# A change to a kernel

A Trainium2 kernel in raw Bass. Each change is traced through the code before it is run; then its result is given, and at the end why.

## The inputs

From the reference program:

~~~python
D_MODEL = 1024
BATCH = 1
SEQ = 512
DEPTH = 2
WINDOWS = (128, 512, 2048)
DILATIONS = (1, 4, 16)
N_GROUPS = 3
HEADS_PER_GROUP = 8
HEAD_DIM = 128
N_ATTN_HEADS = N_GROUPS * HEADS_PER_GROUP
ATTN_OUT_WIDTH = HEADS_PER_GROUP * HEAD_DIM
QKV_WIDTH = N_GROUPS * 3 * HEADS_PER_GROUP * HEAD_DIM
NUM_BUCKETS = 32
MAX_DISTANCE = 2048
LRU_WIDTH = D_MODEL
LRU_BLOCKS = 4
LRU_BLOCK_WIDTH = LRU_WIDTH // LRU_BLOCKS
LRU_CONV_WIDTH = 4
LRU_C = 8.0
D_FF = 3 * D_MODEL
FFN_CONV_WIDTH = 3
RMS_EPS = 1e-6
NEG_INF = -1e30
N_ATTN_LAYERS = (DEPTH + 1) // 2
N_LRU_LAYERS = DEPTH // 2
HEAD_DIM_2 = 64
Q_BLOCK = 128
ROPE_THETA = 10000.0
EPS = 1e-6
NSA_HEADS = 8
NSA_KV_GROUPS = 2
NSA_CMP_LEN = 32
NSA_CMP_STRIDE = 16
NSA_CMP_HIDDEN = 128
NSA_SEL_LEN = 64
NSA_SEL_TOPK = 16
NSA_WINDOW = 512
FORCE_SCORE = 1e9
NSA_WIDTH = NSA_HEADS * HEAD_DIM_2
NSA_KV_WIDTH = NSA_KV_GROUPS * HEAD_DIM_2
FOX_HEADS = 8
FOX_WIDTH = FOX_HEADS * HEAD_DIM_2
MEM_LEN = 256
MEM_HEADS = 4
N_BRANCH = 3
def setup_inputs(seed=0):
    out = dict(first_inputs(seed))
    for name, value in second_inputs(seed + 1).items():
        if name != "x":
            out[name + "_2"] = value
    return out
def setup_inputs(seed=0):
    import zlib
    import numpy as np
    out = dict(_drawn_inputs(seed))
    spreads = {}
    factors = {'lru_ga_b': 8.0,
     'lru_gx_b': 8.0,
     'mem_2': 2.729,
     'norm_g_2': 6.051,
     'mem_norm_g_2': 8.0,
     'nsa_q_norm_2': 8.0,
     'nsa_k_norm_2': 8.0,
     'cmp_pe_k_2': 8.0,
     'cmp_w1_k_2': 3.739,
     'cmp_w2_k_2': 3.663,
     'cmp_pe_v_2': 8.0,
     'fox_q_norm_2': 8.0,
     'fox_k_norm_2': 8.0,
     'mem_q_norm_2': 8.0,
     'mem_k_norm_2': 8.0}
    for name, (base, spread) in spreads.items():
        noise = np.random.default_rng([zlib.crc32(name.encode()), seed]).standard_normal(out[name].shape)
        drawn = base * np.exp(spread * noise) if base else spread * noise
        out[name] = __import__('jax').numpy.asarray(drawn.astype(out[name].dtype))
    for name, factor in factors.items():
        out[name] = (out[name] * factor).astype(out[name].dtype)
    return out
~~~

## The kernel

This version passes the check below. Parts that the changes do not touch are left out, as marked.

~~~python
from contextlib import ExitStack
import numpy as np
import concourse.bass as bass
from concourse import mybir
F32 = mybir.dt.float32
F32R = mybir.dt.float32r
BF16 = mybir.dt.bfloat16
I32 = mybir.dt.int32
ACT = mybir.ActivationFunctionType
ALU = mybir.AluOpType
AX_X = mybir.AxisListType.X
P = 128
T = 512
# ... lines 14 to 18 left out
SLOTS = 3
EPS = 1e-6
HEADS = 8
# ... lines 22 to 24 left out
HD = 64
# ... lines 26 to 28 left out
NC = T // CMP_S - 1
NCP = NC + 1
# ... lines 31 to 33 left out
K_COS, K_SIN, K_ROT, K_MASK, K_CMASK, K_HALF, K_SEL, K_PART = 0, T, 2 * T, 2 * T + P, 2 * T + 2 * P, 2 * T + 3 * P, 2 * T + 3 * P + 2, 2 * T + 3 * P + 10
CONST_COLS = K_PART + 3
F_ROW = 64
# ... lines 37 to 40 left out
class Signal:
    def __init__(self, sem):
        self.sem, self.n, self.value, self.counted, self.engine = sem, 0, {}, False, None
    def on(self, instruction, key=None, by=1):
        instruction.then_inc(self.sem, by)
        if not self.counted:
            assert self.engine in (None, instruction.name), "events of one semaphore come from one engine"
            self.engine = instruction.name
        self.n += by
        self.value[key] = self.n
        return self.sem, self.n
    def __getitem__(self, key):
        return self.sem, self.value[key] if self.counted else 1
class Signals:
    def __init__(self, nc, ctx):
        self.every = []
        def new(name):
            self.every.append(Signal(ctx.enter_context(nc.semaphore(name))))
            return self.every[-1]
        self.unit_loaded = [new(f"unit_loaded_{s}") for s in range(SLOTS)]
        self.gains_loaded, self.ident_loaded = new("gains_loaded"), new("ident_loaded")
        self.x_loaded = [new(f"x_loaded_{k}") for k in range(DC // 2)]
        self.lru_loaded, self.taps_loaded = new("lru_cols_loaded"), new("taps_loaded")
        self.bias_loaded = [new(f"bias_loaded_{s}") for s in range(2)]
# ... lines 65 to 70 stand in the diff
        self.logits_ready, self.turned = new("logits_ready"), new("turned")
        self.weighted, self.rows_turned = new("values_weighted"), new("rows_turned")
        self.rotated, self.compressed = new("rotated"), new("compressed")
        self.hi_done, self.squared = new("hi_done"), new("squared")
        self.wide_ready, self.bank_copied = new("factor_wide_ready"), new("bank_copied")
        self.exponentials, self.turned_out = new("exponentials_done"), new("turned_copied_out")
        self.rows_out, self.act_step = new("rows_copied_out"), new("function_applied")
        self.forget_biased = new("forget_biased")
        self.ones_set = new("ones_set")
        self.lo_done, self.factor_found = new("lo_done"), new("factor_found")
        self.evicted, self.residual_added = new("bank_evicted"), new("residual_added")
        self.squares_added, self.dve_step = new("squares_added"), new("vector_step_done")
        self.biased, self.maximum, self.normalized = new("logits_biased"), new("maximum_found"), new("rows_normalized")
        self.stored, self.roped = new("output_stored"), new("roped")
        self.prepared, self.gate_rows, self.short_turned_out = new("layer_prepared"), new("gate_rows_ready"), new("short_turned_copied_out")
        self.gated = new("output_gated")
        self.widened = new("factor_widened")
# ... lines 88 to 96 left out
class Area:
    def __init__(self, nc, at):
        self.nc, self.at = nc, at
    def take(self, name, shape, dt=F32):
        size = 2 if dt == BF16 else 4
        for n in shape[1:]:
            size *= n
        step = 512 if size >= 512 else 32
        self.at = -(-self.at // step) * step
        t = self.nc.alloc_sbuf_tensor_at(name, shape, dt, offset=self.at)
        self.at += -(-size // 32) * 32
        return t
# ... lines 109 to 116 left out
    def __init__(self, name, src, gain, hi, lo, sq, r, n_tiles=TT, banks=(7, 6), heads=False):
        self.name, self.src, self.gain, self.hi, self.lo, self.sq, self.r = name, src, gain, hi, lo, sq, r
# ... lines 119 to 123 left out
class Core:
# ... lines 125 to 139 left out
    def block_one(self, at):
# ... lines 141 to 143 left out
        self.hi, self.lo = a.take("in_hi", [P, DC, T], F32R), a.take("in_lo", [P, DC, T], F32R)
# ... lines 145 to 159 left out
        a = Area(self.nc, stage)
# ... lines 161 to 164 left out
        a = Area(self.nc, stage)
# ... lines 166 to 169 left out
    def block_two(self, at):
        right = Area(self.nc, 219648)
        self.kk = right.take("consts", [P, CONST_COLS])
        self.cols = right.take("both_layers_cols", [P, 2, LAYER_COLS])
        self.maskb, self.identb = right.take("mask_bf", [P, 2 * P], BF16), right.take("ident_bf", [P, P], BF16)
        right = Area(self.nc, 219648 + 4 * K_MASK)
        self.cmp_p = [right.take(f"cmp_p{j}", [P, P]) for j in range(2)]
        a = Area(self.nc, at)
# ... lines 178 to 180 left out
        self.o_lo = Area(self.nc, -(-a.at // 512) * 512).take("o_lo", [P, 12, T], F32R)
        self.o_all = a.take("o_all", [P, 12, T])
        flat = self.o_all[:, :, :].rearrange("p a b -> p (a b)")
        self.w1 = flat[:, 0:CMP_L * P]
        self.xw = flat[:, CMP_L * P:CMP_L * (P + 2 * NC)].rearrange("p (l n) -> p l n", l=CMP_L)
        inner = a.at
# ... lines 187 to 192 stand in the diff
        self.gate = a.take("gate_rows", [P, TT, 32])
        self.fox_base, self.fox_rhs = a.take("fox_base", [P, T], BF16), a.take("fox_rhs", [P, T], BF16)
        self.nsa_scale, self.nsa_minus = a.take("nsa_scale", [P, 8 * TT]), a.take("nsa_minus", [P, 8 * TT])
# ... lines 196 to 208 stand in the diff
        self.ep_rope = [a.take(f"ep_rope{j}", [P, T]) for j in range(2)]
        self.group_r = [a.take(f"group_r{j}", [P, 64]) for j in range(5)]
        self.group_root = a.take("group_root", [P, 64])
        self.hid_tanh = a.take("cmp_hidden_tanh", [P, 2 * NC])
        self.fw += [a.take(f"forget_work{j}", [P, T]) for j in (1, 2)]
        a.at = -(-a.at // 512) * 512
        self.ep_wide = [Area(self.nc, a.at).take("ep_wide0", [P, T]), Area(self.nc, ropes).take("ep_wide1", [P, T])]
# ... lines 216 to 218 left out
        self.parts = [a.take(f"fox_part{j}", [P, T], BF16) for j in range(3)]
# ... lines 220 to 222 left out
        assert a.at <= 195072, a.at
        a = Area(self.nc, 195072)
        self.ml, self.mh, self.mem = a.take("mem_lo", [P, DC, M], F32R), a.take("mem_hi", [P, DC, M], F32R), a.take("mem_in", [P, DC, M])
        a = Area(self.nc, 195072)
        self.z_sq = [a.take(f"z_square{j}", [P, T]) for j in range(DC)]
        a = Area(self.nc, 195072)
        self.fox_v, self.fox_k, self.fox_q = (a.take(n, [P, 4, T]) for n in ("fox_v", "fox_k", "fox_q"))
        a = Area(self.nc, 195072 + 2 * 4 * T * 4)
        fox_hi = a.take("fox_o_hi", [P, 4, T], F32R)
        a = Area(self.nc, -(-inner // 512) * 512)
        nsa_hi, mem_hi = a.take("nsa_o_hi", [P, 4, T], F32R), a.take("mem_o_hi", [P, 4, T], F32R)
        self.o_hi = [nsa_hi, fox_hi, mem_hi]
        a = Area(self.nc, work)
# ... lines 236 to 267 left out
    for layer in range(2):
# ... lines 269 to 272 left out
    for layer in range(2):
# ... lines 274 to 279 left out
def pe_unit(pe, c, key, jobs):
    assert c.order[c.u] == key, (c.order[c.u], key)
    hi, lo = c.w_hi[c.u % SLOTS], c.w_lo[c.u % SLOTS]
# ... lines 283 to 294 left out
def pe_project(pe, c, key, out, hi, lo, k0=0, start=True, stop=True):
    pe_unit(pe, c, key, [(out, [(k, hi[:, k0 + k, :], lo[:, k0 + k, :]) for k in range(DC)], start, stop)])
def pe_together(pe, c, keys, outs, hi, lo, hi_ready, lo_ready):
    first = c.u
    assert c.order[first:first + len(keys)] == keys
    for k in range(DC):
# ... lines 301 to 303 left out
        for u, out in enumerate(outs):
            if k == 0:
                pe.wait_ge(*c.s.unit_split[first + u])
# ... lines 307 to 368 left out
def dve_norm_chunk(dve, c, z, k):
    dve.wait_ge(*c.s.hi_done[z.name, k])
    c.s.lo_done.on(dve.scalar_tensor_tensor(z.lo[:, k, :], z.src[:, k, :], z.gain[:, k:k + 1], z.hi[:, k, :].bitcast(F32),
                                            ALU.mult, ALU.subtract), (z.name, k))
def dve_rsqrt(dve, c, r, ss, work, scale):
    m, a = work
    step = c.s.dve_step
# ... lines 376 to 380 left out
    for turn in range(3):
# ... lines 382 to 386 left out
        last = dve.scalar_tensor_tensor(r, a, 1.5, r, ALU.add, ALU.mult)
# ... lines 388 to 390 left out
def bank_columns(bank, first, n, rows=P):
# ... lines 392 to 442 left out
def pe_out(pe, c, name, keys, hi, lo, banks, pieces=1, ready=None, begun=0):
# ... lines 444 to 450 left out
def act_out(act, c, name, keys, banks, pieces=1):
    for n in range(DC):
        b = c.bank[banks[n % len(banks)]]
        act.wait_ge(*c.s.unit_multiplied[keys[n * pieces + pieces - 1]])
# ... lines 455 to 591 left out
def dve_softmax_one(dve, c, a, r):
    w, st, bias = c.logit[r % 2], c.stat[r % 2], c.bias[a % 2]
    dve.wait_ge(*c.s.logits_ready[a, r])
# ... lines 595 to 598 left out
    dve_step = c.s.dve_step
# ... lines 600 to 614 left out
def dve_finish_one(dve, c, a):
    dve.wait_ge(*c.s.hi_done["attn_o", a])
# ... lines 617 to 623 left out
        for j, (kind, g) in enumerate(KINDS):
# ... lines 625 to 658 left out
    c.s.act_step.on(act.activation(e, e, ACT.Exp, scale=-1.0), name)
def dve_log_sigmoid(dve, c, out, v, w, name, key):
    e, z2, p = w
    step = c.s.dve_step
# ... lines 663 to 697 left out
    c.s.prepared.on(dve.tensor_scalar(c.half_bias[:, :, :], c.lru[:, 0:64].rearrange("p (n k) -> p k n", k=8)[:, 5:7, :], 0.5, None, ALU.mult), "halves")
# ... lines 699 to 714 left out
def act_ffn(act, c, layer, z, post):
    act_norm_start(act, c, z, lambda k: post_added(c, post, k))
    for n in range(FC):
        s = n % 2
        for half, buf in ((0, c.cg[s]), (1, c.cv[s])):
            w = c.taps[:, 8 * FC * layer + 8 * n + 4 * half:8 * FC * layer + 8 * n + 4 * half + 4]
            act.wait_ge(*c.s.evicted["up", layer, n, half])
            if half == 0 and n >= 2:
                act.wait_ge(*c.s.lo_done["hid", layer, n - 2])
# ... lines 724 to 729 left out
    if layer == 1:
        act.wait_ge(*c.s.lo_done["hid", layer, FC - 1])
# ... lines 732 to 747 left out
def dve_hidden_lo(dve, c, layer, n):
    dve.wait_ge(*c.s.hi_done["hid", layer, n])
    c.s.lo_done.on(dve.tensor_tensor(c.hid_lo[:, n, :], c.cv[n % 2][:, :], c.hid_hi[:, n, :].bitcast(F32), ALU.subtract), ("hid", layer, n))
def dve_ffn(dve, c, layer, z, post, post_gain):
# ... lines 752 to 766 left out
    if layer == 1:
        dve.wait_ge(*c.s.consts_loaded["cols", 1])
# ... lines 769 to 774 left out
def pe_lru(pe, c, z, post):
    pe_post_begin(pe, c, post)
    pe_norm_start(pe, c, z, [("lru_in", n) for n in range(3)])
    for key in LRU_ORDER:
        kind, n = key
# ... lines 780 to 787 left out
        else:
            pe.wait_ge(*c.s.lo_done["lru", 2 * n + 1, "conv"])
# ... lines 790 to 831 left out
def act_lru(act, c, z, post):
    act_norm_start(act, c, z, lambda k: post_added(c, post, k))
    act.wait_ge(*c.s.prepared["halves"])
# ... lines 835 to 862 left out
    raw, w, step = c.bank[LRU_BANKS[n % 4]], c.lru[:, 8 * n:8 * n + 8], c.s.dve_step
# ... lines 864 to 873 left out
def dve_lru_parts(dve, c, n):
    dve.wait_ge(*c.s.hi_done["lru", n, "conv"])
    c.s.lo_done.on(dve.tensor_tensor(c.sl[:, n, :], c.xb[:, n, :], c.sh[:, n, :].bitcast(F32), ALU.subtract), ("lru", n, "conv"))
def dve_lru_root(dve, c, ch):
    step = c.s.dve_step
# ... lines 879 to 889 left out
    step = c.s.dve_step
# ... lines 891 to 898 left out
def dve_lru_out(dve, c, ch):
    dve.wait_ge(*c.s.hi_done["lru", ch, "out"])
# ... lines 901 to 932 left out
    def __init__(self, m, kind, dst, gain=None, heads=2, memory=False):
        self.m, self.kind, self.dst, self.gain, self.heads, self.memory = m, kind, dst, gain, heads, memory
        self.n = M if memory else T
        self.tiles = self.n // P
        self.turn, self.group, self.at = 0, None, None
class Group:
    def __init__(self, c, which, every, col):
# ... lines 940 to 944 left out
        for i, s in enumerate(self.of):
            s.group, s.at = self, i * self.w
def slots(c):
    out = [("key", c.kc[0][:, :]), ("value", c.kc[1][:, :]), ("gates", None)]
    out += [("k", c.sel_k[0][:, :], G_SEL_K), ("k", c.win_k[0][:, :], G_WIN_K)]
    out += [("q", c.nsa_q[:, n, :], G_NSA_Q) for n in range(4)]
# ... lines 951 to 961 left out
    out = [Slot(m, *s) for m, s in enumerate(out)]
    for i, s in enumerate([s for s in out if s.kind in ("q", "k")]):
        s.turn = i
    for i, s in enumerate([s for s in out if s.kind == "rows"]):
        s.turn = i
    groups = [Group(c, which, out, 64 * i) for i, which in
              enumerate(([3, 4, 5, 6, 7, 8], [11, 12, 14, 15], [13, 16, 19, 22], [23, 24, 25, 26], [27, 28, 29, 30]))]
# ... lines 969 to 974 stand in the diff
    if s and s.kind in ("q", "k"):
        yield "sums", s
    if m in groups:
# ... lines 978 to 983 stand in the diff
        yield "turn", s
    if m == 4:
        yield "gates", every[2]
def two_turns_back(every, s):
    kinds = ("rows",) if s.kind == "rows" else ("q", "k")
    return [x for x in every if x.kind in kinds and x.turn == s.turn - 2][0]
# ... lines 990 to 992 left out
def pe_projections(pe, c, layer):
    z, zm = c.layer_norm(layer), c.memory_norm(layer)
    every, groups = slots(c)
# ... lines 996 to 998 left out
    for m in range(SLOTS_TWO + 1):
        if m < SLOTS_TWO:
            s = every[m]
            if m >= 3:
                pe_free(pe, c, m % 4)
                if m == 11:
                    pe.wait_ge(*c.s.lo_done[zm.name, DC - 1])
                    pe.wait_ge(*c.s.wide_ready[zm.name])
                hi, lo = (zm.hi, zm.lo) if s.memory else (z.hi, z.lo)
                pe_project(pe, c, ("z", layer, m), c.bank[m % 4][:, 0:s.n], hi, lo)
            c.free[m % 4] = c.s.squared["ep", layer, m] if s.kind in ("q", "k") else c.s.evicted["z", layer, m]
        for what, s in later(every, groups, m):
            pe_later(pe, c, layer, what, s)
# ... lines 1012 to 1015 left out
def pe_later(pe, c, layer, what, s):
# ... lines 1017 to 1046 left out
    elif what == "gates":
# ... lines 1048 to 1053 left out
def act_projections(act, c, layer):
    z, zm = c.layer_norm(layer), c.memory_norm(layer)
    every, groups = slots(c)
# ... lines 1057 to 1064 left out
    for m in range(SLOTS_TWO + 1):
        for what, s in later(every, groups, m):
            if what == "turn":
                act.wait_ge(*c.s.rows_turned[layer, s.m])
# ... lines 1069 to 1074 stand in the diff
            next(memory, None)
        if m == 9:
            act.wait_ge(*c.s.forget_biased[layer])
# ... lines 1078 to 1083 stand in the diff
        act.wait_ge(*c.s.factor_spread["ep", layer, s.m - 2])
    r = s.group.r[:, s.at:s.at + s.group.w]
    c.s.widened.on(act.activation(c.ep_wide[s.m % 2][:, :].rearrange("p (h d) -> p h d", d=HD), r.unsqueeze(2).to_broadcast([P, 2 * s.tiles, HD]), ACT.Copy), (layer, s.m))
def act_epilogue(act, c, layer, s, every):
    bank = c.bank[s.m % 4]
    if s.kind in ("q", "k"):
        act.wait_ge(*c.s.unit_multiplied["z", layer, s.m])
        gain = c.cols[:, layer, C_GAINS + s.gain:C_GAINS + s.gain + 1]
        c.s.bank_copied.on(act.activation(s.dst, bank[:, 0:s.n], ACT.Copy, scale=gain), ("z", layer, s.m))
        if s.turn >= 2:
            act.wait_ge(*c.s.tokens_summed["ep", layer, two_turns_back(every, s).m])
        c.s.squared.on(act.activation(c.ep_sq[s.turn % 2][:, 0:s.n], bank[:, 0:s.n], ACT.Square), ("ep", layer, s.m))
    elif s.kind == "gates":
# ... lines 1097 to 1100 left out
def dve_projections(dve, c, layer):
    z, zm = c.layer_norm(layer), c.memory_norm(layer)
    every, groups = slots(c)
    compressed, memory, forget = dve_compressed(dve, c, layer), dve_memory(dve, c, layer, zm), dve_forget(dve, c, layer)
    if layer == 0:
        dve_norm_start(dve, c, z, ("down", 1), c.gain(3, 1))
    else:
        dve_norm_factor(dve, c, z)
        dve.wait_ge(*c.s.wide_ready[z.name])
# ... lines 1110 to 1115 stand in the diff
            dve.memset(c.hid[:, :, NC:NCP], 0.0)
            c.s.dve_step.on(dve.memset(c.xw[:, :, :], 0.0), ("blank", layer))
        if m == 8:
            dve_forget_blank(dve, c)
# ... lines 1120 to 1123 left out
        if m < SLOTS_TWO:
            dve_epilogue(dve, c, layer, every[m], every, zm if every[m].memory else z)
# ... lines 1126 to 1130 left out
def dve_forget_blank(dve, c):
    dve.memset(c.fox_base[:, :], 0.0)
    d = c.s.dve_step.on(dve.memset(c.fox_rhs[:, :], 0.0))
    dve.wait_ge(*d)
    dve.memset(c.fox_base[F_ROW:F_ROW + 32, :], 1.0)
    c.s.dve_step.on(dve.memset(c.fox_rhs[F_ROW + 32:P, :], 1.0))
def dve_epilogue(dve, c, layer, s, every, z):
    bank = c.bank[s.m % 4]
    if s.kind in ("q", "k"):
        return
    dve.wait_ge(*c.s.unit_multiplied["z", layer, s.m])
    if s.kind == "rows":
        if s.turn >= 2:
            dve.wait_ge(*c.s.rows_turned[layer, two_turns_back(every, s).m])
        last = dve.tensor_tensor(c.ep_vt[s.turn % 2][:, 0:s.n], bank[:, 0:s.n], z.wide, ALU.mult)
    elif s.kind == "gates":
        dve.tensor_tensor(c.gs[0:32, :], bank[0:32, :], z.wide[0:32, :], ALU.mult)
        last = dve.tensor_tensor(c.fr[F_ROW:P, :], bank[F_ROW:P, :], z.wide[F_ROW:P, :], ALU.mult)
    else:
        last = dve.tensor_tensor(s.dst, bank[:, :], z.wide, ALU.mult)
    c.s.evicted.on(last, ("z", layer, s.m))
def dve_later(dve, c, layer, what, s, z):
    if what == "factors":
        dve_group_factors(dve, c, layer, s, z)
    elif what == "spread":
        dve.wait_ge(*c.s.factor_spread["ep", layer, s.m])
        dve.wait_ge(*c.s.bank_copied["z", layer, s.m])
        c.s.stored.on(dve.tensor_tensor(s.dst, s.dst, c.bank[6][:, 0:s.n], ALU.mult), ("ep", layer, s.m))
    elif what == "rope":
# ... lines 1160 to 1176 stand in the diff
def dve_group_factors(dve, c, layer, g, z):
    step, count = c.s.dve_step, len(g.of)
    dve.wait_ge(*c.s.tokens_summed["ep", layer, g.last])
# ... lines 1180 to 1186 left out
    d = step.on(dve.tensor_scalar(m, m, EPS, None, ALU.add))
# ... lines 1188 to 1190 left out
    d = step.on(dve.tensor_scalar(r.bitcast(I32), a.bitcast(I32), -1.0, float(0x5F3759DF), ALU.mult, ALU.add))
    for _ in range(3):
# ... lines 1193 to 1197 left out
        d = step.on(dve.scalar_tensor_tensor(r, a, 1.5, r, ALU.add, ALU.mult))
    dve.wait_ge(*d)
    c.s.factor_found.on(dve.tensor_tensor(split(g.r), split(r), f, ALU.mult), ("ep", layer, g.last))
    if g.last in (8, 22):
        name, scale, minus, first, by = {8: ("nsa_scale", c.nsa_scale, c.nsa_minus, 2, HD ** -0.5), 22: ("mem_scale", c.mem_scale, c.mem_minus, 0, P ** -0.5)}[g.last]
        dve.scalar_tensor_tensor(split(scale[:, :]), split(r)[:, first:, :], by, f[:, first:, :], ALU.mult, ALU.mult)
        step.on(dve.scalar_tensor_tensor(split(minus[:, :]), split(r)[:, first:, :], -by, f[:, first:, :], ALU.mult, ALU.mult), (name, layer))
# ... lines 1205 to 1218 left out
    _, layer = z.name
# ... lines 1220 to 1273 left out
def act_compress(act, c, layer, which):
    yield
    act.wait_ge(*c.s.compressed[layer, which])
    if which:
        act.wait_ge(*c.s.compressed[layer, "keys"])
# ... lines 1279 to 1285 left out
def act_compressed(act, c, layer):
# ... lines 1287 to 1290 left out
    act.wait_ge(*c.s.compressed[layer, "keys"])
# ... lines 1292 to 1305 left out
def dve_compress(dve, c, layer, which):
# ... lines 1307 to 1310 left out
    else:
        dve.wait_ge(*c.s.roped[layer, 0])
# ... lines 1313 to 1344 left out
def dve_forget(dve, c, layer):
    k, w, parts, step = c.kk, c.fw, c.parts, c.s.dve_step
    lo, hi, top = slice(F_ROW, P), slice(F_ROW + 32, P), slice(F_ROW, F_ROW + 32)
    raw, rest, acc = c.fr, w[1], w[2]
    dve.wait_ge(*c.s.forget_biased[layer])
    yield from dve_log_sigmoid(dve, c, raw[lo, :], raw[lo, :], [a[lo, :] for a in w], ("forget", layer), ("log_f", layer))
    dve.wait_ge(*step["log_f", layer])
    d = step.on(dve.memset(w[0][lo, :], 1.0))
    yield
    dve.wait_ge(*d)
    d = step.on(dve.tensor_tensor_scan(rest[lo, :], w[0][lo, :], raw[lo, :], 0.0, ALU.mult, ALU.add))
    yield
    dve.wait_ge(*d)
    d = step.on(dve.tensor_scalar(rest[lo, :], rest[lo, :], 8.0, None, ALU.mult))
    yield
    for j in range(3):
        dve.wait_ge(*d)
        d = step.on(dve.tensor_copy(parts[j][lo, :], rest[lo, :]))
        yield
        if j < 2:
            dve.wait_ge(*d)
            d = step.on(dve.tensor_tensor(rest[lo, :], rest[lo, :], parts[j][lo, :], ALU.subtract))
            yield
    dve.wait_ge(*d)
    d = step.on(dve.tensor_scalar(acc[lo, :], parts[0][lo, :], k[lo, K_PART:K_PART + 1], None, ALU.mult))
    yield
    for j in (1, 2):
        dve.wait_ge(*d)
        d = step.on(dve.scalar_tensor_tensor(acc[lo, :], parts[j][lo, :], k[lo, K_PART + j:K_PART + j + 1], acc[lo, :], ALU.mult, ALU.add))
        yield
    dve.wait_ge(*d)
    step.on(dve.tensor_scalar(c.fox_rhs[top, :], acc[top, :], -1.0, None, ALU.mult))
    yield
# ... lines 1378 to 1386 stand in the diff
        self.q = slice(i * P, i * P + P)
        self.keys, self.width = {"cmp": P, "mem": M}.get(kind, (i + 1) * P), P if kind in ("cmp", "mem") else HD
        self.which = {"cmp": 0, "sel": 1, "win": 2}.get(kind)
        self.heads, self.tiles = 2 if kind == "cmp" else 1, self.keys // P
        self.index = self.t = None
def tasks_of(layer):
    def tile(n, i):
        out = [Task(layer, n, i, 0, "cmp")] + [Task(layer, n, i, j, kind) for j in range(2) for kind in ("sel", "win")]
        return out + [Task(layer, n, i, j, "fox") for j in range(2)] + [Task(layer, n, i, 0, "mem")]
    out = []
    for n in range(4):
        for a, b in ((0, 3), (1, 2)):
            for pair in zip(tile(n, a), tile(n, b)):
                out += pair
# ... lines 1401 to 1407 stand in the diff
SILU_DVE = [{max(step + 3, STAGE + 3): j for step, j in g.items()} for g in GATES]
BACK = {5: 0, 7: 1, 9: 2}
BACK_HI, BACK_LO = {6: 0, 8: 1, 10: 2}, {7: 0, 9: 1, 11: 2}
TAIL_MERGE = {TASKS: (0, 1), TASKS + 1: (1, 2), TASKS + 2: (2, 0), TASKS + 3: (3, 3), TASKS + 4: (4, 4)}
STEPS = TASKS + 12
def values_of(c, t):
# ... lines 1414 to 1418 left out
    if t.kind == "fox":
        return [c.fox_v[:, s, n * P + j * HD:n * P + (j + 1) * HD] for s in range(t.i + 1)]
    return [(c.sel_v if t.kind == "sel" else c.win_v)[:, s, j * HD:(j + 1) * HD] for s in range(t.i + 1)]
def probabilities(c, t):
    return c.cmp_p[t.index % 2] if t.kind == "cmp" else c.at_p[t.index % 3]
def pe_attend(pe, c, layer):
    z, tasks = c.layer_norm(layer), tasks_of(layer)
    pe.wait_ge(*c.s.roped[layer, 8])
    pe.wait_ge(*c.s.stored["cmp", layer])
    for now in range(STEPS):
        if now < TASKS:
            pe_logits(pe, c, tasks[now])
        if 0 <= now - 2 < TASKS:
            pe_turn(pe, c, tasks[now - 2])
        if 0 <= now - 4 < TASKS:
            pe_output(pe, c, tasks[now - 4])
        n, step = divmod(now, CHUNK)
        if n < 4 and step in GATES[n]:
# ... lines 1437 to 1439 left out
            c.free[7] = c.s.evicted["silu", layer, u]
        if n and step in BACK:
            pe_back(pe, c, layer, n - 1, BACK[step], 6 if now == TASKS + 7 else 7)
        if now in TAIL_MERGE:
            j, b = TAIL_MERGE[now]
            pe_merge_unit(pe, c, layer, z, 0, j)
        if now == TASKS + 7:
# ... lines 1447 to 1454 left out
def pe_logits(pe, c, t):
    b, q, i, j, last = c.bank[t.index % 3], t.q, t.i, t.j, slice(t.i * P, (t.i + 1) * P)
    pe_free(pe, c, t.index % 3)
    c.free[t.index % 3] = c.s.exponentials[t.t]
    if t.kind == "cmp":
        mask = c.maskb[:, P + NCP * i:P + NCP * (i + 1)].unsqueeze(1).to_broadcast([P, 2, NCP])
        out = b[:, 0:2 * NCP].rearrange("p (g n) -> p g n", n=NCP)
        pe.matmul(out, c.nsa_q[:, t.n, q], c.cmp_k[:, :, :], start=True, stop=False)
        m = pe.matmul(out, c.identb[:, :], mask, start=False, stop=True)
    elif t.kind == "mem":
        m = pe.matmul(b[:, 0:M], c.mem_q[:, t.n, q], c.mem_k[:, t.n, :], start=True, stop=True)
    elif t.kind == "fox":
        pe.wait_ge(*c.s.stored["ep", t.layer, 24 + 2 * t.n])
# ... lines 1468 to 1478 stand in the diff
    u = 3 + t.index % 2
    b, p = c.bank[u], probabilities(c, t)
    pe.wait_ge(*c.s.exponentials[t.t])
    pe_free(pe, c, u)
# ... lines 1483 to 1486 left out
def pe_output(pe, c, t):
    u = 5 + t.index % 2
    o, pt, values = c.bank[u][:, 0:t.width], c.at_pt[t.index % 3], values_of(c, t)
    if t.index == 0:
# ... lines 1491 to 1495 left out
    for s, v in enumerate(values):
# ... lines 1497 to 1499 left out
def act_attend(act, c, layer):
    tasks = tasks_of(layer)
    for now in range(STEPS):
        if 0 <= now - 2 < TASKS:
            t = tasks[now - 2]
            act.wait_ge(*c.s.turned[t.t])
            if t.index >= 3:
                act.wait_ge(*c.s.weighted[t.t - 3])
            c.s.turned_out.on(act.activation(c.at_pt[t.index % 3][:, 0:t.keys], c.bank[3 + t.index % 2][:, 0:t.keys], ACT.Copy), t.t)
        if now < TASKS:
            t = tasks[now]
            st = c.at_st[t.index % 6]
            act.wait_ge(*c.s.maximum[t.t])
            if t.index >= 3:
                act.wait_ge(*c.s.turned[t.t - 3])
            if t.index < 2:
                act.wait_ge(*c.s.prepared["cmp_blank"])
            for h in range(t.heads):
                keys = slice(NCP * h, NCP * h + NC) if t.kind == "cmp" else slice(0, t.keys)
                m = act.activation(probabilities(c, t)[:, keys], c.bank[t.index % 3][:, keys], ACT.Exp,
# ... lines 1520 to 1525 stand in the diff
            act_silu(act, c, layer, n, SILU_ACT[n][step])
        if n and step in BACK_HI:
            j = BACK_HI[step]
            act.wait_ge(*c.s.gated["back", layer, n - 1, j])
            c.s.hi_done.on(act.activation(c.o_hi[j][:, n - 1, :], c.o_all[:, n - 1 + 4 * j, :], ACT.Copy), ("back", layer, n - 1, j))
def act_stage(act, c, layer, n, tasks):
    if n:
        act.wait_ge(*c.s.logits_ready[tasks[CHUNK * n - 3].t])
# ... lines 1534 to 1536 left out
    for j in range(2):
        h = slice(j * HD, (j + 1) * HD)
        d = act.activation(c.fq[j][h, :], c.fox_q[h, n, :], ACT.Copy)
    c.s.act_step.on(d, ("staged", layer, n))
def act_silu(act, c, layer, n, j):
    act.wait_ge(*c.s.evicted["silu", layer, 3 * n + j])
    act.wait_ge(*c.s.act_step["staged", layer, n])
    if j:
        act.wait_ge(*c.s.dve_step["silu", layer, n, j - 1])
    c.s.act_step.on(act.activation(c.fox_q[:, n, :], c.o_all[:, n + 4 * j, :], ACT.Tanh), ("silu", layer, n, j))
def exp_scale(c, t, h):
    if t.kind == "fox":
        return HD ** -0.5
# ... lines 1550 to 1556 left out
def dve_attend(dve, c, layer):
    z, step, tasks = c.layer_norm(layer), c.s.dve_step, tasks_of(layer)
# ... lines 1559 to 1562 left out
    for now in range(STEPS):
        if 0 <= now - 5 < TASKS:
            dve_store(dve, c, tasks[now - 5])
        if now < TASKS:
            t = tasks[now]
            st = c.at_st[t.index % 6]
            dve.wait_ge(*c.s.logits_ready[t.t])
            if t.t >= 6:
                dve.wait_ge(*c.s.stored[t.t - 6])
            bank = c.bank[t.index % 3]
            logits = bank[:, 0:2 * NCP].rearrange("p (g n) -> p g n", n=NCP)[:, :, 0:NC] if t.kind == "cmp" else bank[:, 0:t.keys]
            dmax = step.on(dve.reduce_max(st[:, 0:t.heads], logits, AX_X))
        if 0 <= now - 1 < TASKS:
            a = tasks[now - 1]
            sa = c.at_st[a.index % 6]
# ... lines 1578 to 1582 left out
        if now < TASKS:
# ... lines 1584 to 1589 left out
        if 0 <= now - 1 < TASKS:
# ... lines 1591 to 1593 left out
                dve.wait_ge(*d)
                step.on(dve.tensor_tensor(sa[:, 10:12], sa[:, 8:10], c.gate[:, a.i, 3 * a.n:3 * a.n + 13:12], ALU.mult), ("factor", a.t))
            elif a.which is not None:
                dve.wait_ge(*d)
# ... lines 1598 to 1603 stand in the diff
            dve_silu(dve, c, layer, n, SILU_DVE[n][r])
        if n and r in BACK_LO:
            dve_back_lo(dve, c, layer, n - 1, BACK_LO[r])
        if n and r in BACK:
            dve_back(dve, c, layer, n - 1, BACK[r], 6 if now == TASKS + 7 else 7)
def dve_silu_half(dve, c, layer, z, n, j):
    dve.wait_ge(*c.s.unit_multiplied["silu", layer, 3 * n + j])
    c.s.evicted.on(dve.scalar_tensor_tensor(c.o_all[:, n + 4 * j, :], c.bank[7][:, :], 0.5, z.wide, ALU.mult, ALU.mult), ("silu", layer, 3 * n + j))
def dve_silu(dve, c, layer, n, j):
    o = c.o_all[:, n + 4 * j, :]
    dve.wait_ge(*c.s.act_step["silu", layer, n, j])
    c.s.dve_step.on(dve.scalar_tensor_tensor(o, c.fox_q[:, n, :], 1.0, o, ALU.add, ALU.mult), ("silu", layer, n, j))
def dve_back(dve, c, layer, n, j, b):
    o = c.o_all[:, n + 4 * j, :]
    dve.wait_ge(*c.s.rows_turned["back", layer, n, j])
    dve.wait_ge(*c.s.dve_step["silu", layer, n, j])
    c.s.gated.on(dve.tensor_tensor(o, c.bank[b][:, :], o, ALU.mult), ("back", layer, n, j))
def dve_back_lo(dve, c, layer, n, j):
    dve.wait_ge(*c.s.hi_done["back", layer, n, j])
    c.s.lo_done.on(dve.tensor_tensor(c.o_lo[:, n + 4 * j, :], c.o_all[:, n + 4 * j, :], c.o_hi[j][:, n, :].bitcast(F32), ALU.subtract), ("back", layer, n, j))
def dve_store(dve, c, t):
    st, o = c.at_st[t.index % 6], c.bank[5 + t.index % 2][:, 0:t.width]
    kind = {"fox": 1, "mem": 2}.get(t.kind, 0)
    out = c.o_rows[t.n % 2][kind][:, t.i, t.j * HD:t.j * HD + t.width]
# ... lines 1628 to 1632 left out
    if t.kind in ("sel", "win"):
# ... lines 1634 to 1648 left out
def pe_merge(pe, c, layer):
    z = c.layer_norm(layer)
    for i in range(4):
# ... lines 1652 to 1654 left out
        for br in range(3):
            banks = [(6 + 2 * br + e) % 8 for e in range(2)]
            pe.wait_ge(*c.s.lo_done["back", layer, 3, br])
# ... lines 1658 to 1661 left out
            for e, b in enumerate(banks):
# ... lines 1663 to 1667 left out
    pieces = pe_together(pe, c, [("w_out", layer, n) for n in range(2)], [c.bank[b][:, :] for b in W_OUT_BANKS[0:2]], c.uh, c.ul,
                         lambda k: ready(c.s.hi_done, k), lambda k: ready(c.s.lo_done, k))
# ... lines 1670 to 1678 left out
def act_merge(act, c, layer):
    for i in range(4):
# ... lines 1681 to 1683 left out
        for e in range(2):
            act.wait_ge(*c.s.dve_step["sum", layer, i, e])
            c.s.hi_done.on(act.activation(c.uh[:, 2 * i + e, :], c.g[3 * e][:, :], ACT.Copy), ("merge", layer, i, e))
    if layer == 0:
# ... lines 1688 to 1693 stand in the diff
    else:
        for k in range(1, DC, 2):
            act.wait_ge(*c.s.residual_added["w_out", 1, k])
            c.s.out_stored.on(act.dma_start(c.t["out"][:, (k - 1) * T:(k + 1) * T], c.x[:, k - 1:k + 1, :].rearrange("p a b -> p (a b)")), k, 16)
        act.wait_ge(*c.s.out_stored[DC - 1])
def dve_merge(dve, c, layer):
    z, g, step = c.layer_norm(layer), [b[:, :] for b in c.g], c.s.dve_step
    for i in range(4):
        for j in range(6):
            dve.wait_ge(*c.s.unit_multiplied["merge", layer, i, j])
            if i:
                dve.wait_ge(*(c.s.lo_done["merge", layer, i - 1, j // 3] if j % 3 == 0 else step["add", layer, i - 1, j]))
            c.s.evicted.on(dve.tensor_tensor(g[j], c.bank[j][:, :], z.wide, ALU.mult), ("merge", layer, i, j))
        for br in range(3):
            for e in range(2):
# ... lines 1709 to 1712 left out
                if br:
                    dve.wait_ge(*d)
                    d = step.on(dve.tensor_tensor(g[3 * e], g[3 * e], g[j], ALU.add), ("add", layer, i, j))
                step.value["sum", layer, i, e] = d[1]
        for e in range(2):
            dve.wait_ge(*c.s.hi_done["merge", layer, i, e])
            c.s.lo_done.on(dve.tensor_tensor(c.ul[:, 2 * i + e, :], g[3 * e], c.uh[:, 2 * i + e, :].bitcast(F32), ALU.subtract), ("merge", layer, i, e))
# ... lines 1720 to 1739 left out
    for layer in range(2):
# ... lines 1741 to 1743 left out
def act_program(act, c):
# ... lines 1745 to 1758 left out
    act.wait_ge(*c.s.consts_loaded["cols", 1])
    for layer in range(2):
# ... lines 1761 to 1773 left out
    for layer in range(2):
# ... lines 1775 to 1777 left out
def pool_program(pool, c):
    begins = {("up", 0, 0, 0): "attn_out", ("lru_in", 0): ("down", 0), ("up", 1, 0, 0): "lru_out", ("z", 0, 0): ("down", 1)}
    post = {c.order.index(key) + SLOTS - 1: name for key, name in begins.items()}
    for u in range(len(c.order)):
# ... lines 1782 to 1785 left out
        d = c.s.unit_hi.on(pool.tensor_scalar(c.w_hi[s][:, :], c.w_raw[s][:, :], 1.0, 0.0, ALU.mult, ALU.add))
        pool.wait_ge(*d)
        for quarter in range(4):
            w = slice(quarter * D // 4, (quarter + 1) * D // 4)
            last = pool.tensor_tensor(c.w_lo[s][:, w], c.w_raw[s][:, w], c.w_hi[s][:, w].bitcast(F32), ALU.subtract)
# ... lines 1791 to 1798 stand in the diff
        c.s.unit_loaded[s].on(sp.dma_start(c.w_raw[s][:, :], c.t["units"][u]), u, 16)
def build(nc, t, out):
    with ExitStack() as ctx:
        c = Core(nc, ctx, {**t, "out": out})
        c.order = unit_order()
        counting = [Counting(name) for name in ("SyncE", "GpSimd", "TensorE", "ScalarE", "VectorE")]
        for engines in (counting, [nc.sync, nc.gpsimd, nc.tensor, nc.scalar, nc.vector]):
            for program, engine in zip((sp_program, pool_program, pe_program, act_program, dve_program), engines):
                program(engine, c)
            for signal in c.s.every:
# ... lines 1809 to 1815 left out
def _bias_rows(rel_bias):
    u = np.arange(P)
    out = np.empty((HEADS, P, DIL * T + 2 * P), np.float32)
    def put(lo, m, valid, dil, g):
        rows = rel_bias[_bucket(np.clip(m, 0, P) * dil)]
        for h in range(HEADS):
            out[h, :, lo:lo + m.shape[1]] = np.where(valid, rows[:, :, g * HEADS + h], np.float32(NEG))
# ... lines 1823 to 1837 left out
def _layout_one(i):
    f = {k: np.asarray(v) for k, v in i.items()}
    qkv = _units(f["attn_w_qkv"][0]).reshape(GROUPS, 3, HEADS, P, D)
    order = [(2, 0), (2, 1), (2, 2), (0, 0), (1, 0), (0, 1), (1, 1), (0, 2), (1, 2)]
    parts = [qkv[g, kind, h][None] for h in range(HEADS) for kind, g in order]
# ... lines 1843 to 1857 left out
    for layer in range(2):
# ... lines 1859 to 1868 left out
def _layout_two(i):
# ... lines 1870 to 1872 left out
    parts, cols, w1 = [], [], []
    for layer in range(2):
# ... lines 1875 to 1886 left out
        silu = np.stack([_units(w[:, 1304:1816][:, pair]), _units(w[:, 3360:3872]), _units(w[:, 4384:4896])])
# ... lines 1888 to 1890 left out
        fb = np.zeros(P, np.float32)
# ... lines 1892 to 1918 left out
    halves = np.stack([p < HD, p >= HD], axis=1)
    inside = (p >= F_ROW) & (p % 32 < 24)
    sel = np.stack([inside & (p % 8 == h) for h in range(8)], axis=1)
    part = np.stack([inside & (p % 32 // 8 == j) for j in range(3)], axis=1)
    consts = np.concatenate([np.cos(ang), np.sin(ang), rot, mask, cmask.reshape(P, P), halves, sel, part], axis=1)
# ... lines 1924 to 1942 left out
~~~

## The check

Each version is built for the chip and then run in the instruction-level simulator with its race detector on. The run must end, and the outputs must be finite and agree with the reference within bounds. A version can fail by a data race, a semaphore race, a deadlock, NaN or inf, wrong values, a read of memory that it has not written, or a refusal by the build. The simulator fills memory that was never written with NaN and refuses most reads of bytes that still belong to an earlier tile.

## Change 1, to the kernel above

~~~diff
--- before.py
+++ after.py
@@ -65,6 +65,7 @@
         self.consts_loaded = new("consts_loaded")
         self.w1_loaded, self.mem_loaded = new("cmp_w1_loaded"), new("mem_loaded")
         self.out_stored = new("out_stored")
+        self.halves_moved = new("halves_moved")
         self.unit_hi, self.unit_split, self.post_added = new("unit_hi_done"), new("unit_split"), new("post_added")
         self.unit_multiplied = new("unit_multiplied")
         self.tokens_summed, self.factor_spread = new("tokens_summed"), new("factor_spread")
@@ -187,6 +188,10 @@
         self.nsa_q, self.mem_q = a.take("nsa_q", [P, 4, T]), a.take("mem_q", [P, 4, T])
         merged = a.at
         self.sel_k, self.win_k = ([a.take(f"{n}{j}", [P, T]) for j in range(2)] for n in ("sel_k", "win_k"))
+        b = Area(self.nc, merged)
+        self.key_parts = [[b.take(f"{n}{j}", [P, T], F32R) for j in range(2)] for n in ("sel_k_parts", "win_k_parts")]
+        b = Area(self.nc, 219648)
+        self.q_lo = [b.take(f"nsa_q_lo{j}", [P, T], F32R) for j in range(2)]
         self.sel_v, self.win_v = a.take("sel_v", [P, TT, P]), a.take("win_v", [P, TT, P])
         self.mem_k, self.mem_v = a.take("mem_k", [P, 4, M]), a.take("mem_v", [P, MT, T])
         self.cmp_k, self.cmp_v = a.take("cmp_k", [P, 2, NCP]), a.take("cmp_v", [P, P])
@@ -196,13 +201,15 @@
         self.mem_scale, self.mem_minus = a.take("mem_scale", [P, 4 * TT]), a.take("mem_minus", [P, 4 * TT])
         a.at = -(-a.at // 512) * 512
         late = a.at
-        self.fb = a.take("fox_base_head", [P, 8, T], BF16)
-        work = a.at
+        self.q_hi = [a.take(f"nsa_q_hi{j}", [P, T], F32R) for j in range(2)]
+        self.fb = a.take("fox_base_head", [P, 2, T], BF16)
+        a = Area(self.nc, late)
+        self.key_lo = [a.take(f"key_lo{j}", [P, T], F32R) for j in range(2)]
         a = Area(self.nc, late)
         self.kc = [a.take(n, [P, T]) for n in ("cmp_src_k", "cmp_src_v")]
         self.gs = self.fr = a.take("gate_cols_and_forget", [P, T])
         self.fw = [a.take("forget_work0", [P, T])]
-        assert a.at == work
+        work = a.at
         self.ep_sq = [a.take(f"ep_sq{j}", [P, T]) for j in range(2)]
         self.ep_vt = [a.take(f"ep_vt{j}", [P, T]) for j in range(2)]
         ropes = a.at
@@ -969,6 +976,8 @@
     return out, {g.last + 1: g for g in groups}
 SPREAD = {10: 3, 11: 4, 17: 11, 18: 12, 19: 14, 20: 15, 28: 23, 29: 24, 30: 25, 31: 26, 32: 27, 33: 28, 34: 29, 35: 30}
 ROPE = {3: 0, 12: 3, 13: 4, 23: 5, 24: 6, 25: 7, 26: 8}
+KEY_HALVES = {13: 3, 14: 4}
+QUERY_HALVES = 28
 SLOTS_TWO = 35
 def later(every, groups, m):
     s = every[m - 1] if 1 <= m <= SLOTS_TWO else None
@@ -978,6 +987,8 @@
         yield "factors", groups[m]
     if m in SPREAD:
         yield "spread", every[SPREAD[m]]
+    if m in KEY_HALVES:
+        yield "halves", every[KEY_HALVES[m]]
     if m in ROPE:
         yield "rope", every[ROPE[m]]
     if s and s.kind == "rows":
@@ -1069,6 +1080,15 @@
                 c.s.rows_out.on(act.activation(s.dst, c.bank[4][:, 0:s.n].rearrange("p (t n) -> p t n", n=P), ACT.Copy), (layer, s.m))
             if what == "spread" and s.heads == 2:
                 act_widen(act, c, layer, s)
+            if what == "halves":
+                act.wait_ge(*c.s.dve_step["key", layer, s.m])
+                for j, parts in enumerate(c.key_parts[s.m - 3]):
+                    h = slice(j * HD, (j + 1) * HD)
+                    d = act.activation(parts[h, :], c.ep_rope[0][h, :], ACT.Copy)
+                c.s.hi_done.on(d, ("key", layer, s.m))
+        if m == QUERY_HALVES:
+            act.wait_ge(*c.s.roped[layer, 5])
+            act_query_hi(act, c, layer, 0)
         if m >= 4:
             next(compressed, None)
             next(memory, None)
@@ -1078,6 +1098,17 @@
             act_log_sigmoid(act, c, c.fw[0][F_ROW:P, :], c.fr[F_ROW:P, :], ("forget", layer))
         if m < SLOTS_TWO:
             act_epilogue(act, c, layer, every[m], every)
+def act_query_hi(act, c, layer, n):
+    for j in range(2):
+        h = slice(j * HD, (j + 1) * HD)
+        d = act.activation(c.q_hi[j][h, :], c.nsa_q[h, n, :], ACT.Copy)
+    c.s.hi_done.on(d, ("query", layer, n))
+def dve_query_lo(dve, c, layer, n):
+    dve.wait_ge(*c.s.hi_done["query", layer, n])
+    for j in range(2):
+        h = slice(j * HD, (j + 1) * HD)
+        d = dve.tensor_tensor(c.q_lo[j][h, :], c.nsa_q[h, n, :], c.q_hi[j][h, :].bitcast(F32), ALU.subtract)
+    c.s.lo_done.on(d, ("query", layer, n))
 def act_widen(act, c, layer, s):
     act.wait_ge(*c.s.factor_found["ep", layer, s.group.last])
     if s.m >= 25:
@@ -1110,6 +1141,8 @@
     for m in range(SLOTS_TWO + 1):
         for what, s in later(every, groups, m):
             dve_later(dve, c, layer, what, s, zm if s.memory else z)
+        if m == QUERY_HALVES + 1:
+            dve_query_lo(dve, c, layer, 0)
         if m == 3:
             dve_norm_heads(dve, c, z)
         if m == 2:
@@ -1160,17 +1193,22 @@
         dve.wait_ge(*c.s.rotated[layer, s.m])
         if s.m:
             dve.wait_ge(*c.s.roped[layer, 0 if s.m == 3 else s.m - 1])
+        if layer and not s.m:
+            dve.wait_ge(*c.s.consts_loaded["angles"])
         c.s.dve_step.on(dve.tensor_tensor(c.ep_rope[0][:, :], s.dst, c.kk[:, K_COS:K_COS + T], ALU.mult))
         d = c.s.dve_step.on(dve.tensor_tensor(c.ep_rope[1][:, :], c.bank[5][:, :], c.kk[:, K_SIN:K_SIN + T], ALU.mult), ("rot", layer, s.m))
         dve.wait_ge(*d)
         if s.kind == "k":
-            first, second = (c.sel_k, c.win_k)[s.m - 3]
-            dve.memset(second[0:HD, :], 0.0)
-            dve.memset(first[HD:P, :], 0.0)
-            dve.tensor_tensor(second[HD:P, :], c.ep_rope[0][HD:P, :], c.ep_rope[1][HD:P, :], ALU.add)
-            c.s.roped.on(dve.tensor_tensor(first[0:HD, :], c.ep_rope[0][0:HD, :], c.ep_rope[1][0:HD, :], ALU.add), (layer, s.m))
+            c.s.dve_step.on(dve.tensor_tensor(c.ep_rope[0][:, :], c.ep_rope[0][:, :], c.ep_rope[1][:, :], ALU.add), ("key", layer, s.m))
         else:
             c.s.roped.on(dve.tensor_tensor(s.dst, c.ep_rope[0][:, :], c.ep_rope[1][:, :], ALU.add), (layer, s.m))
+    elif what == "halves":
+        lo = c.key_lo[s.m - 3]
+        dve.wait_ge(*c.s.hi_done["key", layer, s.m])
+        for j, parts in enumerate(c.key_parts[s.m - 3]):
+            h = slice(j * HD, (j + 1) * HD)
+            d = dve.tensor_tensor(lo[h, :], c.ep_rope[0][h, :], parts[h, :].bitcast(F32), ALU.subtract)
+        c.s.roped.on(d, (layer, s.m))
     elif what == "gates":
         dve.wait_ge(*c.s.rows_turned[layer, s.m])
         c.s.gate_rows.on(dve.tensor_scalar(c.gate[:, :, :], c.bank[4][:, 0:TT * 32].rearrange("p (t n) -> p t n", n=32), 0.5, 0.5, ALU.mult, ALU.add), layer)
@@ -1378,9 +1416,11 @@
     d = step.on(dve.tensor_copy(c.fox_base[hi, :], acc[hi, :]))
     yield
     dve.wait_ge(*d)
-    for h in range(8):
-        d = step.on(dve.tensor_scalar(c.fb[:, h, :], c.fox_base[:, :], k[:, K_SEL + h:K_SEL + h + 1], None, ALU.mult), ("fox_base", layer, h))
-        yield
+    dve_fox_base(dve, c, layer, 0)
+    yield
+def dve_fox_base(dve, c, layer, n):
+    for h in (2 * n, 2 * n + 1):
+        c.s.dve_step.on(dve.tensor_scalar(c.fb[:, h % 2, :], c.fox_base[:, :], c.kk[:, K_SEL + h:K_SEL + h + 1], None, ALU.mult), ("fox_base", layer, h))
 class Task:
     def __init__(self, layer, n, i, j, kind):
         self.layer, self.n, self.i, self.j, self.kind = layer, n, i, j, kind
@@ -1401,7 +1441,7 @@
     for index, t in enumerate(out):
         t.index, t.t = index, layer * len(out) + index
     return out
-CHUNK, TASKS, STAGE = 32, 128, 5
+CHUNK, TASKS, STAGE, LAST_NSA = 32, 128, 5, 25
 GATES = [{1: 0, 13: 1, 23: 2}] + 3 * [{11: 0, 18: 1, 25: 2}]
 GATE_OUT = [{step + 1: j for step, j in g.items()} for g in GATES]
 SILU_ACT = [{max(step + 2, STAGE + 2): j for step, j in g.items()} for g in GATES]
@@ -1468,11 +1508,14 @@
         pe.wait_ge(*c.s.dve_step["fox_base", t.layer, 2 * t.n + j])
         pe.wait_ge(*c.s.act_step["staged", t.layer, t.n])
         pe.matmul(b[:, 0:t.keys], c.fq[j][:, q], c.fox_k[:, t.n, 0:t.keys], start=True, stop=False)
-        pe.matmul(b[:, 0:t.keys], c.fb[:, 2 * t.n + j, q], c.fox_rhs[:, 0:t.keys], start=False, stop=False)
+        pe.matmul(b[:, 0:t.keys], c.fb[:, j, q], c.fox_rhs[:, 0:t.keys], start=False, stop=False)
         m = pe.matmul(b[:, last], c.identb[:, :], c.maskb[:, 0:P], start=False, stop=True)
     else:
-        k = (c.sel_k if t.kind == "sel" else c.win_k)[j]
-        pe.matmul(b[:, 0:t.keys], c.nsa_q[:, t.n, q], k[:, 0:t.keys], start=True, stop=False)
+        if t.index % CHUNK == 2:
+            pe.wait_ge(*c.s.halves_moved["query", t.layer, t.n])
+        k = c.key_parts[0 if t.kind == "sel" else 1][j]
+        pe.matmul(b[:, 0:t.keys], c.q_hi[j][:, q], k[:, 0:t.keys], start=True, stop=False)
+        pe.matmul(b[:, 0:t.keys], c.q_lo[j][:, q], k[:, 0:t.keys], start=False, stop=False)
         m = pe.matmul(b[:, last], c.identb[:, :], c.maskb[:, 0:P], start=False, stop=True)
     c.s.logits_ready.on(m, t.t)
 def pe_turn(pe, c, t):
@@ -1520,6 +1563,9 @@
                                    scale=exp_scale(c, t, h), bias=st[:, 2 + h:3 + h], accum_out=st[:, 4 + h:5 + h])
             c.s.exponentials.on(m, t.t)
         n, step = divmod(now, CHUNK)
+        if n < 3 and step == LAST_NSA + 1:
+            act.wait_ge(*c.s.logits_ready[tasks[now - 1].t])
+            act_query_hi(act, c, layer, n + 1)
         if n < 4 and step == STAGE:
             act_stage(act, c, layer, n, tasks)
         if n < 4 and step in SILU_ACT[n]:
@@ -1598,6 +1644,11 @@
                 col = 3 * a.n + 12 * a.j + a.which
                 step.on(dve.tensor_scalar(sa[:, 10:11], sa[:, 8:9], c.gate[:, a.i, col:col + 1], None, ALU.mult), ("factor", a.t))
         n, r = divmod(now, CHUNK)
+        if n < 3 and r == LAST_NSA + 2:
+            dve_query_lo(dve, c, layer, n + 1)
+        if 0 < n < 4 and r == 1:
+            dve.wait_ge(*c.s.logits_ready[tasks[CHUNK * n - 3].t])
+            dve_fox_base(dve, c, layer, n)
         if n < 4 and r in GATE_OUT[n]:
             dve_silu_half(dve, c, layer, z, n, GATE_OUT[n][r])
         if n < 4 and r in SILU_DVE[n]:
@@ -1688,6 +1739,7 @@
         z = c.layer_norm(1)
         act.wait_ge(*c.s.unit_multiplied["branch", 0, 3, 2])
         c.s.w1_loaded.on(act.dma_start(c.w1, c.t["cmp_w1"][2]), (1, 0), 16)
+        c.s.consts_loaded.on(act.dma_start(c.kk[:, 0:2 * T], c.t["consts"][:, 0:2 * T]), "angles", 16)
         for k in range(DC):
             act.wait_ge(*c.s.residual_added["w_out", 0, k])
             act_norm_chunk(act, c, z, k)
@@ -1791,8 +1843,34 @@
         c.s.unit_split.on(last, u)
         if u in post:
             pool_post(pool, c, post[u])
+def sp_move_keys(sp, c, layer, m):
+    first, second = c.key_parts[m - 3]
+    lo = c.key_lo[m - 3]
+    sp.wait_ge(*c.s.roped[layer, m])
+    c.s.halves_moved.on(sp.dma_start(first[HD:P, :].bitcast(F32), lo[0:HD, :].bitcast(F32)), by=16)
+    c.s.halves_moved.on(sp.dma_start(second[0:HD, :].bitcast(F32), lo[HD:P, :].bitcast(F32)), ("key", layer, m), 16)
+def sp_move_queries(sp, c, layer, n):
+    sp.wait_ge(*c.s.hi_done["query", layer, n])
+    c.s.halves_moved.on(sp.dma_start(c.q_hi[0][HD:P, :].bitcast(F32), c.q_hi[0][0:HD, :].bitcast(F32)), by=16)
+    c.s.halves_moved.on(sp.dma_start(c.q_hi[1][0:HD, :].bitcast(F32), c.q_hi[1][HD:P, :].bitcast(F32)), by=16)
+    sp.wait_ge(*c.s.lo_done["query", layer, n])
+    c.s.halves_moved.on(sp.dma_start(c.q_lo[0][HD:P, :].bitcast(F32), c.q_lo[0][0:HD, :].bitcast(F32)), by=16)
+    c.s.halves_moved.on(sp.dma_start(c.q_lo[1][0:HD, :].bitcast(F32), c.q_lo[1][HD:P, :].bitcast(F32)), ("query", layer, n), 16)
+def sp_moves(c):
+    moves = {}
+    for layer in range(2):
+        for m, s in KEY_HALVES.items():
+            moves[c.order.index(("z", layer, m)) + 7] = (sp_move_keys, layer, s)
+        moves[c.order.index(("z", layer, QUERY_HALVES + 1)) + 6] = (sp_move_queries, layer, 0)
+        for n in range(1, 4):
+            moves[c.order.index(("silu", layer, 3 * n - 1)) + 6] = (sp_move_queries, layer, n)
+    return moves
 def sp_program(sp, c):
+    moves = sp_moves(c)
     for u in range(len(c.order)):
+        if u in moves:
+            move, layer, n = moves[u]
+            move(sp, c, layer, n)
         s = u % SLOTS
         if u >= SLOTS:
             sp.wait_ge(*c.s.unit_split[u - SLOTS])
~~~

### Trace

1. Diff, in order.
- `halves_moved` is a new semaphore.
- `key_parts` (4 × 2048 B, F32R) lies over `sel_k`/`win_k`. `q_lo` (4096 B) lies at 219648.
- At `late`: `q_hi` 4096 B then `fb` 2048 B; `key_lo` 4096 B; `kc`, `gs/fr`, `fw[0]`. `work` stays at `late` + 8192.
- `later` gains "halves" at m = 13, 14. ACT gains the key hi copy and `act_query_hi`; DVE gains the lo parts.
- Rope waits for "angles"; key rope adds in place in `ep_rope[0]`; "halves" gives `roped`.
- `fb` is made two heads at a time. The logits use two F32R matmuls plus the mask.
- Attention gains query refreshes at steps 26 and 27, and a `fox_base` refresh at step 1.
- ACT reloads cos/sin after layer 0. SP gains `sp_move_keys` and `sp_move_queries`.

2. Is the arithmetic right? For j=0, `key_parts[..][0]` holds k_hi in rows 0:64, and rows 64:128 get `lo[0:HD]`, which is k_lo. `q_hi[0]` holds q_hi in both halves after the DMA. The first matmul gives q_hi·k_hi + q_hi·k_lo, and the second gives q_lo times both. For j=1 the halves are mirrored. Every partition has a writer, so the removed zero memsets are not missed. DVE operands share a start partition (0 or 64), and moving halves across partitions is left to DMA. The operands are legal by the printed shapes.

3. Do rope and halves follow each other safely? At m=12 DVE writes `ep_rope[0]` and signals `dve_step["key",layer,3]`. At m=13 ACT waits for that, copies hi and gives `hi_done`; DVE waits, writes `key_lo[0]` and gives `roped[3]`. "halves" is yielded before "rope", so rope 4 waits for `roped[layer, 3]` only after it has been issued. At m=14 the same holds for slot 4, and rope 5 at m=23 waits for `roped[4]`. ACT overwrites `sel_k[0]` bytes only after rope's product has read them. No cycle shows.

4. Does `q_lo` destroy cos/sin too early? They occupy 2 × 2048 B from 219648, exactly `q_lo`. The last rope is m=26; its cos product precedes the sin product, and `dve.wait_ge(*d)` follows both. `q_lo` is written at m=29. K_ROT begins at byte 4096 of the area and is untouched. For layer 1 ACT reloads 2T columns after `unit_multiplied["branch",0,3,2]`, and rope 0 waits for "angles". The other issuers of `consts_loaded` are left out, so the one-engine assertion cannot be checked there.

5. Are the attention refreshes timed right? A chunk is 32 tasks: 0,1 cmp; 2–9 sel/win; 10–13 fox; 14,15 mem; 16,17 cmp; 18–25 sel/win; 26–29 fox; 30,31 mem. At step 26 ACT waits for `logits_ready` of task 25, the last sel/win. DVE at step 27 waits for `hi_done`. PE waits at index%32 == 2, before the first sel/win. For `fb`, DVE at step 1 waits for `tasks[CHUNK*n-3]`, local task 29, the last fox; PE fox waits on `fox_base` 2n+j. These reuses close.

6. Can counts on `halves_moved` be met wrongly? Layer 0: keys 32 and 64, then queries 128, 192, 256, 320. Query 0's wait is 128, every increment so far. Query 1's DMAs need `hi_done["query",0,1]`, which follows task 25 and so PE's wait for 128. Layer 1 starts only after 320 was awaited. No other increment can fill a count.

7. Can SP block for ever? The key move precedes the load of unit z20; z19 is already issued, while `roped[3]` needs only m=13. Query 0 precedes the unit after z34 and needs m=28, 29. Query 1 precedes the load at silu 2 + 6; loading silu 7 needs the split of silu 4, hence silu 1 multiplied, at step 13 of chunk 0. Query 2 needs silu 4 multiplied (chunk 1, step 18), query 3 silu 7 (chunk 2, step 18). Each is ahead of PE's wait at index 2, if order beyond silu 11 is as the keys suggest. No deadlock appears.

8. `key_lo` over `kc`: when is `kc` last read? `key_lo[0]` is written at DVE m=13 and `key_lo[1]` at m=14. The compression reads `kc` in `dve_compress`, whose copying lines are left out. The verdict cannot rest on them.

9. `q_hi` over `key_lo`: who finished reading `key_lo`? SP issues `first[HD:P] <- lo[0:HD]` and `second[0:HD] <- lo[HD:P]` after `roped`. These are asynchronous reads. At m=28 ACT runs `act.wait_ge(*c.s.roped[layer, 5])` and then writes `q_hi[0][0:64]`, the very bytes of `key_lo[0][0:64]`, and `q_hi[1][64:128]` over `key_lo[1][64:128]`. `roped[5]` is a DVE event and is no direct wait on the DMA. The only wait on `halves_moved` anywhere is PE's for "query", which comes later; ("key", layer, m) is recorded and never awaited. SP's own query moves then write the remaining halves of `key_lo`, again without a wait for the key moves.

10. Does something indirect order it? ACT's earlier epilogues need `unit_multiplied` of z27, whose weights were loaded by later DMAs on the same SP queue. The Trainium skill's DMA page says a later descriptor's completion in one queue of one engine guarantees earlier ones finished reading, and 64 and 128 partitions both give k=16. So on silicon these reads are probably over. The same page says the ordering an author has is the completion semaphore, and that placing both on one queue is no substitute. A detector that orders by awaited semaphores would see ACT's write beside an unawaited DMA read.

11. Remaining: `fb` over `fr`: `fr` is last read by the scan, whose step is awaited. Layer 1 `kc` writes over `q_hi` follow all attention. Both close.

12. Weighing: arithmetic, counts and SP placement hold. The weak place is step 9, an overwrite of `key_lo` bytes with no wait on the key moves, met first at m=28 of layer 0. Only same-queue DMA behaviour protects it. The forecast is that the race detector reports it; a pass remains quite possible if queue order is credited.

Verdict before the run: it fails with a data race (chance of passing: 43 in 100).

### Result

The version passed the check. It also gave the right result on a Trainium2 chip.

## Why change 1 passed

A near version was refused by the build:

~~~text
ValueError: only gpsimd can initiate dmas that cast (dtypes that differ, or float32r to float32r), but attempted to cast in_=AP(tensor=SBTensorHandle(name='key_lo0_176', shape=VecI64([128, 512]), dtype=dt.float32r, base_partition=0, manual_sbuf_range=(160256, 162304), manual_base_name='key_lo0', donated_from=None), offset=0, ap=[[512, 64], [1, 512]], const_val=None, runtime_checks=(), dep_tracking_offset=None) to out=AP(tensor=SBTensorHandle(name='sel_k_parts0_154', shape=VecI64([128, 512]), dtype=dt.float32r, base_partition=0, manual_sbuf_range=(135680, 137728), manual_base_name='sel_k_parts0', donated_from=None), offset=32768, ap=[[512, 64], [1, 512]], const_val=None, runtime_checks=(), de [cut]
~~~

From that version to this one:

~~~diff
--- before.py
+++ after.py
@@ -1848,13 +1848,13 @@
     lo = c.key_lo[m - 3]
     sp.wait_ge(*c.s.roped[layer, m])
-    c.s.halves_moved.on(sp.dma_start(first[HD:P, :], lo[0:HD, :]), by=16)
-    c.s.halves_moved.on(sp.dma_start(second[0:HD, :], lo[HD:P, :]), ("key", layer, m), 16)
+    c.s.halves_moved.on(sp.dma_start(first[HD:P, :].bitcast(F32), lo[0:HD, :].bitcast(F32)), by=16)
+    c.s.halves_moved.on(sp.dma_start(second[0:HD, :].bitcast(F32), lo[HD:P, :].bitcast(F32)), ("key", layer, m), 16)
 def sp_move_queries(sp, c, layer, n):
     sp.wait_ge(*c.s.hi_done["query", layer, n])
-    c.s.halves_moved.on(sp.dma_start(c.q_hi[0][HD:P, :], c.q_hi[0][0:HD, :]), by=16)
-    c.s.halves_moved.on(sp.dma_start(c.q_hi[1][0:HD, :], c.q_hi[1][HD:P, :]), by=16)
+    c.s.halves_moved.on(sp.dma_start(c.q_hi[0][HD:P, :].bitcast(F32), c.q_hi[0][0:HD, :].bitcast(F32)), by=16)
+    c.s.halves_moved.on(sp.dma_start(c.q_hi[1][0:HD, :].bitcast(F32), c.q_hi[1][HD:P, :].bitcast(F32)), by=16)
     sp.wait_ge(*c.s.lo_done["query", layer, n])
-    c.s.halves_moved.on(sp.dma_start(c.q_lo[0][HD:P, :], c.q_lo[0][0:HD, :]), by=16)
-    c.s.halves_moved.on(sp.dma_start(c.q_lo[1][0:HD, :], c.q_lo[1][HD:P, :]), ("query", layer, n), 16)
+    c.s.halves_moved.on(sp.dma_start(c.q_lo[0][HD:P, :].bitcast(F32), c.q_lo[0][0:HD, :].bitcast(F32)), by=16)
+    c.s.halves_moved.on(sp.dma_start(c.q_lo[1][0:HD, :].bitcast(F32), c.q_lo[1][HD:P, :].bitcast(F32)), ("query", layer, n), 16)
 def sp_moves(c):
     moves = {}
~~~

The tightest place is the reuse of `key_lo` by `q_hi`: both are taken at `late`, and `sp_move_keys` reads `key_lo` by DMA with no later wait on ("key", layer, m). SP issues those moves before the loads of z20 and z21. ACT passes `act.wait_ge(*c.s.unit_multiplied["z", layer, s.m])` for z27 before `act_query_hi` at m = 28, and that unit's weights came by a later SP DMA. The DMA skill page says that when a later descriptor of one queue on one engine completes, earlier ones have finished reading. Sixty-four partitions and the 128-partition load both give k = 16, so the reads are over. How the simulator orders them is likely the same; no message shows it. The moved halves are covered by PE's wait for 128, the sum of all increments so far.

The near version shows what the bitcasts do. Its `sp.dma_start(first[HD:P, :], lo[0:HD, :])` joined two float32r tensors, and the build said only gpsimd may start DMAs that cast, "float32r to float32r" included. With `.bitcast(F32)` on both sides the move is a plain float32 copy that SP may issue. The rule stands in the message, and the DMA page agrees.

The trace in hindsight. The forecast was wrong. Step 10 found the deciding rule, that a later completion implies the earlier reads are finished, and the wait on z27 that uses it. Step 12 then set it aside for an assumed detector that honours only awaited semaphores. The page's warning that one queue is no substitute concerns a DMA reading what an earlier DMA writes. Here ACT overwrites what an earlier DMA only reads, the case the rule covers. Following `moves[c.order.index(("z", layer, m)) + 7]` to z20 and z21, then to the z27 wait, would have closed step 9.

Step 2 declared operands legal without testing the SP copies of F32R tensors. It never quoted `.bitcast(F32)` in `sp_move_keys` or `sp_move_queries`, though the near version, which lacks it, was refused by the build. The counts 32, 64, 128, 192, 256, 320 and the task indices recount correctly.

To carry over. When a compute engine overwrites a DMA's source without awaiting that DMA, look for an awaited later DMA on the same queue and engines, which proves the reads finished. When F32R tiles are copied from SP, check that both sides are bitcast to F32.
